# A change to a kernel

A Trainium2 kernel in raw Bass. Each change is traced through the code before it is run; then its result is given, and at the end why.

## The inputs

From the reference program:

~~~python
D_MODEL = 1024
BATCH = 1
SEQ = 512
DEPTH = 1
D_MIX = D_MODEL
N_MIXERS = 4
GROUP_W = D_MIX // N_MIXERS
HEAD_DIM = 64
N_HEADS_G = GROUP_W // HEAD_DIM
SSD_STATE = 128
SSD_CONV = 4
SSD_CHUNK = 128
RWKV_DECAY_LORA = 32
RWKV_A_LORA = 32
RWKV_GATE_LORA = 64
RWKV_GN_EPS = 64e-5
GLA_DK = GROUP_W // 2
GLA_HEAD_K = GLA_DK // N_HEADS_G
GLA_GATE_LORA = 16
GLA_GATE_TAU = 16.0
GLA_CHUNK = 64
MLSTM_CONV = 4
MLSTM_CHUNK = 64
N_EXPERTS = 32
TOP_K = 4
D_EXPERT = D_MODEL
SWIGLU_LIMIT = 7.0
SWIGLU_ALPHA = 1.702
EXPERT_BLOCK = 128
PLE_DIM = 256
DEEPNORM_ALPHA = (2 * DEPTH) ** 0.25
DEEPNORM_BETA = (8 * DEPTH) ** -0.25
LN_EPS = 1e-5
NORM_EPS = 1e-5
SSD_SPLITS = (GROUP_W, GROUP_W, SSD_STATE, SSD_STATE, N_HEADS_G)
RWKV_SPLITS = (GROUP_W, GROUP_W, GROUP_W, RWKV_DECAY_LORA, RWKV_A_LORA, RWKV_GATE_LORA)
GLA_SPLITS = (GLA_DK, GLA_DK, GROUP_W, GLA_GATE_LORA, GROUP_W)
MLSTM_SPLITS = (GROUP_W, GROUP_W, GROUP_W, N_HEADS_G, N_HEADS_G, GROUP_W)
DEPTH_2 = 2
def setup_inputs(seed=0):
    out = dict(first_inputs(seed))
    for name, value in second_inputs(seed + 1).items():
        if name != "x":
            out[name + "_2"] = value
    return out
def setup_inputs(seed=0):
    import zlib
    import numpy as np
    out = dict(_drawn_inputs(seed))
    spreads = {}
    factors = {'mlstm_i_b': 8.0,
     'da_lambda_2': 3.295,
     'da_norm_g_2': 21.443,
     'hg_lb_fwd_2': 8.0,
     'hg_lb_bwd_2': 8.0,
     'hg_norm_g_2': 29.585,
     'conv_b_2': 6.618,
     'mem_2': 3.163,
     'w_mem_kv_2': 3.192}
    for name, (base, spread) in spreads.items():
        noise = np.random.default_rng([zlib.crc32(name.encode()), seed]).standard_normal(out[name].shape)
        drawn = base * np.exp(spread * noise) if base else spread * noise
        out[name] = __import__('jax').numpy.asarray(drawn.astype(out[name].dtype))
    for name, factor in factors.items():
        out[name] = (out[name] * factor).astype(out[name].dtype)
    return out
~~~

## The kernel

This version passes the check below. Parts that the changes do not touch are left out, as marked.

~~~python
from contextlib import ExitStack, contextmanager
import numpy as np
import concourse.bass as bass
from concourse import mybir
F32 = mybir.dt.float32
I32 = mybir.dt.int32
F32R = mybir.dt.float32r
ALU = mybir.AluOpType
ACT = mybir.ActivationFunctionType
AX = mybir.AxisListType
P = 128
S = 512
# ... lines 13 to 138 left out
        sems = [ctx.enter_context(nc.semaphore(n)) for n in names]
# ... lines 140 to 146 left out
        sems = [ctx.enter_context(nc.semaphore(n)) for n in names]
# ... lines 148 to 284 left out
NORM_SEMS = ["x_mean", "x_centred", "x_squared", "x_var", "x_root", "x_inverse", "x_spread", "x_scaled", "x_biased",
             "x_high", "x_low"]
EARLY_SEMS = ["e_summed", "e_shift", "e_prepared", "e_centred", "e_squared"]
# ... lines 288 to 325 left out
        mm = K.nc.tensor.matmul(out[32 * c:32 * c + 32, 0:P], weight, sq[:, c * P:(c + 1) * P], start=False, stop=stop)
    return mm
class Norm:
    def __init__(self, K, x, gain, bias, mu, spare, sq, root, sems, high=None, low=None):
# ... lines 330 to 442 left out
def last_norm(K, x, gain, bias, out):
    nc = K.nc
    with ExitStack() as ctx:
        sq = K.sb(ctx, "sq", [P, DT, S])
        root = K.sb(ctx, "root", [P, P])
        with stage(nc, *NORM_SEMS, "stored") as (block, *sems):
# ... lines 449 to 466 left out
def transposes(K, items):
    nc = K.nc
    with ExitStack() as ctx:
        bank = K.ps(ctx, "bank", [P, 4, NT, P])
        with stage(nc, "turned", "taken_v", "taken_a") as (block, turned, taken_v, taken_a):
            @block.tensor
            def _(pe):
                for n, (src, dst) in enumerate(items):
# ... lines 475 to 480 left out
                    mm.then_inc(turned, 1)
            @block.vector
            def _(dve):
                for n, (src, dst) in enumerate(items):
                    if n % 2 == 0:
                        dve.wait_ge(turned, n + 1)
                        nc.vector.tensor_copy(dst, bank[:, n % 4, 0:src.shape[1] // P, 0:src.shape[0]]).then_inc(taken_v, 1)
            @block.scalar
            def _(act):
                for n, (src, dst) in enumerate(items):
                    if n % 2 == 1:
                        act.wait_ge(turned, n + 1)
# ... lines 493 to 554 left out
def recurrences(K, U, gate_up, g, bonus, y, memory):
    nc = K.nc
    L = [slice(c * P, (c + 1) * P) for c in range(NT)]
# ... lines 558 to 563 left out
    with ExitStack() as ctx:
# ... lines 565 to 594 left out
        names = ["own", "a_own", "picked", "logit", "r_mean", "turned", "v_taken", "a_ready", "g_abs", "g_exp", "g_log", "rows_ready",
# ... lines 596 to 604 left out
        with stage(nc, *names, *MEMORY_SEMS) as (block, *sems):
            memory.signals(sems[len(names):])
            (own, a_own, picked, logit, r_mean, turned, v_taken, a_ready, g_abs, g_exp, g_log, rows_ready,
# ... lines 608 to 630 left out
            def _(pe):
# ... lines 632 to 640 left out
                def turn(n):
# ... lines 642 to 645 left out
                    mm.then_inc(turned, 1)
# ... lines 647 to 831 left out
            def _(act):
                step = Own(act, a_own)
                def turned_part(n):
                    act.wait_ge(turned, n + 1)
# ... lines 836 to 1142 left out
def opening(K, a, x, y, U, lora, gate_up, g, bonus):
    nc = K.nc
    L = [slice(c * P, (c + 1) * P) for c in range(NT)]
# ... lines 1146 to 1150 left out
    with ExitStack() as c1:
# ... lines 1152 to 1178 left out
        py, pz, pzt = ([G[:, 2 * f + i, :].rearrange("p (h t) -> p h t", t=P) for i in range(2)] for f in range(3))
# ... lines 1180 to 1191 left out
        names = ["x_in0", "x_in1", "cols_in", "const_in", "loaded0", "loaded1", "x_high", "x_low", "high_ready", "low_ready", "product",
                 "taken", "own", "a_own", "mixed", "th_ready", "lora_out", "gates", "g_taken", "kk_sq", "kk_sum", "kk_root", "diffs",
                 "exps", "rk", "rk_sum", "bonus_ready", "keys_ready", "turned", "taken_v", "taken_a", "paired", "masked", "ident_in",
                 "level_ready", "y_ready", "y_taken", "z_ready", "x_ready", "pk_made", "pk_masked", "rhs_ready", "rhs_taken", "sa_ready",
                 "sa_taken", "contrib", "started_ready", "chunk_done", "convolved", "active"]
        with stage(nc, *names) as (block, *sems):
            (x_in0, x_in1, cols_in, const_in, loaded0, loaded1, x_high, x_low, high_ready, low_ready, product,
             taken, own, a_own, mixed, th_ready, lora_out, gates, g_taken, kk_sq, kk_sum, kk_root, diffs,
             exps, rk, rk_sum, bonus_ready, keys_ready, turned, taken_v, taken_a, paired, masked, ident_in,
# ... lines 1201 to 1218 left out
            def _(pe):
# ... lines 1220 to 1258 left out
                def turn(n):
# ... lines 1260 to 1269 left out
                    mm.then_inc(turned, 1)
# ... lines 1271 to 1397 left out
            def _(act):
# ... lines 1399 to 1407 left out
                def after(n):
                    act.wait_ge(product, n + 1)
                    if n == U_TILES - 10:
                        act.wait_ge(bonus_ready, 1)
                        act.wait_ge(turned, 2)
# ... lines 1413 to 1426 left out
                def turned_part(n):
                    act.wait_ge(turned, n + 1)
# ... lines 1429 to 1487 left out
            def _(dve):
# ... lines 1489 to 1504 left out
                def turned_part(n):
                    dve.wait_ge(turned, n + 1)
# ... lines 1507 to 1525 left out
                def conv(i, back):
                    u, name, t = CONVS[i]
                    turn = U[:, GOG + i % 2, :]
                    if back == 0:
                        dve.wait_ge(taken, IN_ORDER.index(u) + 1)
                        dve.wait_ge(turned, 2)
# ... lines 1532 to 1670 left out
def arrival(K, a, x, y, gates, kept, saved, gain, bias):
    nc = K.nc
    with ExitStack() as ctx:
# ... lines 1674 to 1704 left out
        names = [f"loaded{r}" for r in range(3)] + ["first_split_h",
            "parts", "parts_taken", "router_in", "b_in", "b_split_h", "b_split_l", "zeroed", "stored", "y_split_h", "y_split_l", "w_split_h", "w_split_l", "product",
            "taken", "own", "logits", "shifted", "exps", "turned", "tokens", "x_in0", "x_in1", "x_summed"]
        with stage(nc, *names, *NORM_SEMS) as (block, *sems):
            loaded = sems[:3]
            (first_split_h, parts, parts_taken, router_in, b_in, b_split_h, b_split_l, zeroed, stored, y_split_h, y_split_l, w_split_h, w_split_l, product,
             taken, own, logits, shifted, exps, turned, tokens, x_in0, x_in1, x_summed) = sems[3:len(names)]
# ... lines 1712 to 1748 left out
            def _(pe):
# ... lines 1750 to 1780 left out
                def turn(k):
# ... lines 1782 to 1785 left out
                    mm.then_inc(turned, 1)
# ... lines 1787 to 1800 left out
            def _(act):
# ... lines 1802 to 1816 left out
                for k in range(DT):
                    act.wait_ge(turned, k + 1)
# ... lines 1819 to 1884 left out
def mixture(K, a, x, gates, kept, saved, gain, shift):
# ... lines 1886 to 1888 left out
    with ExitStack() as ctx:
# ... lines 1890 to 1900 left out
        before = K.sb(ctx, "before", [P, NT - 1, EXPERTS])
# ... lines 1902 to 1930 left out
        with stage(nc, *[f"loaded{r}" for r in range(RAW)], "mask_ready", "placed", "few_ready", "number_ready", "g_high", "copied", "gates_turned",
                   "gates_taken", "late_ready", "late_turned", "late_taken", "spilled", "counted", "cleared", "step_done", "down_in", "over_ready", "bias_in", "w_high", "w_low", "used", "relu", "sigmoid",
                   "h_ready", "own", "turned", "t_high", "t_low", "sel_ready", "slots_ready", "idx_ready", "gathered",
                   "x_turned", "rows_high", "rows_low", "y_ready", "scattered", "trash_ready", "ones_ready", "spared", "issued", "returned", "paid",
                   "down_made", "down_added", *REST_SEMS, *EMBED_SEMS, *NORM_SEMS) as (block, *sems):
            loaded = sems[:RAW]
            n_own = len(sems) - len(REST_SEMS) - len(EMBED_SEMS) - len(NORM_SEMS)
            (mask_ready, placed, few_ready, number_ready, g_high, copied, gates_turned, gates_taken, late_ready, late_turned, late_taken, spilled, counted,
             cleared, step_done, down_in, over_ready, bias_in, w_high, w_low, used, relu, sigmoid, h_ready, own, turned, t_high, t_low, sel_ready, slots_ready,
# ... lines 1940 to 2019 left out
            def _(pe):
# ... lines 2021 to 2033 left out
                def turn(e, c, first):
# ... lines 2035 to 2041 left out
                    mm.then_inc(turned, 1)
# ... lines 2043 to 2113 left out
            def _(act):
# ... lines 2115 to 2130 left out
                def turned_high(e, c):
                    act.wait_ge(turned, e * 2 + (c + 1))
# ... lines 2133 to 2389 left out
class Embedding:
    def __init__(self, K, ctx, sems, a, x, gain, bias, acc, bank, mu, spare):
# ... lines 2392 to 2410 left out
        (self.p_in, self.v_in, self.p_split_h, self.p_split_l, self.v_split_h, self.v_split_l, self.e_made, self.e_taken, self.turned, self.added,
# ... lines 2412 to 2425 left out
    def tensor(self, pe):
# ... lines 2427 to 2440 left out
        def turn(k):
# ... lines 2442 to 2447 left out
            mm.then_inc(self.turned, 1)
# ... lines 2449 to 2515 left out
    def vector(self, dve):
# ... lines 2517 to 2522 left out
        for k in range(DT):
            dve.wait_ge(self.turned, k + 1)
# ... lines 2525 to 2582 left out
def mixers(K, a, layer, x, cs, sn, gain, bias):
# ... lines 2584 to 2586 left out
    with ExitStack() as ctx:
# ... lines 2588 to 2593 left out
        with ExitStack() as c1:
# ... lines 2595 to 2604 left out
                        late["da_parts"] = K.sb(c2, "da_parts", [P, 2, H, S], F32R)
                    if name == "sums":
                        late["ahead_0"] = K.sb(c2, "ahead", [P, 2, D], F32R)
                    if name == "z0":
                        late["ahead_1"] = K.sb(c2, "ahead", [P, 2, D], F32R)
                    if name == "dv":
                        late["positions"] = K.sb(c2, "positions", [P, S], I32)
                quad[name] = K.sb(c1, name, [P, H, S])
            ends = K.sb(c1, "ends", [P, H, NT])
            lb = K.sb(c1, "lb", [P, 3, 2, H])
            eps = K.sb(c1, "eps", [P, 2])
            neglam = K.sb(c1, "neglam", [P, 2])
            pr = K.sb(c1, "pr", [64, 2])
            top = K.sb(c1, "top", [P, 2, 2])
            total = K.sb(c1, "total", [P, 2, 2])
            mtop = K.sb(c1, "mtop", [P, 2, 2])
            mtotal = K.sb(c1, "mtotal", [P, 2, 2])
            acc = K.ps(c1, "acc", [P, 2, 512])
            L = K.ps(c1, "lev", [P, 4, 512])
            X0 = K.mu
            X1 = K.spare
            kk = [quad["hff"], quad["hfb"]]
            q, b, att, vt, hout = quad["hq"], quad["sums"], quad["att"], quad["vt"], quad["hout"]
            z = [quad["z0"], quad["z1"], quad["z2"]]
            dq, dk, dv = quad["dq"], quad["dk"], quad["dv"]
            dvt, hgate, mx, dout = quad["hff"], quad["hfb"], quad["hq"], quad["sums"]
            prob, mem_kv, mout = quad["z0"], quad["vt"], quad["z1"]
            hsq, hsd, dsq = quad["z1"], quad["z2"][:, 0, :], quad["z2"][:, 0:2, :]
            dsd = quad["z2"][:, 2, :].rearrange("p (h t) -> p h t", t=P)
            xsq = [quad["z0"], quad["z1"]]
            dparts = late["da_parts"]
            ahead, given = K.ahead, 0 if K.ahead is None else FIRST_TILES
            queries = quad["hq"][:, :, :].rearrange("p h s -> p (h s)")
            totals = quad["sums"][:, :, :].rearrange("p h s -> p (h s)")
            next_raw = [queries[:, 0:D], queries[:, D:2 * D], totals[:, 0:D]]
            next_high = [late["ahead_0"][:, 1, :], late["ahead_1"][:, 0, :], late["ahead_1"][:, 1, :]]
            pos, angle, turns = late["positions"], dk[:, 0, :], dk[:, 1, :]
            attt = att[:, :, :].rearrange("p h s -> p (h s)")
            pT = attt[:, 0:1024].rearrange("p (a t q) -> p a t q", a=2, q=P)
            mvt = attt[:, 1024:2048].rearrange("p (t c) -> p t c", t=2)
            kv_k = mem_kv[:, 0:2, :].rearrange("p a (h m) -> p (a h) m", m=MEM)
            kv_v = mem_kv[:, 2:4, :].rearrange("p a (h m) -> p (a h) m", m=MEM)
            att4 = att[:, :, :].rearrange("p c (h t) -> p c h t", t=P)
            kt4 = z[0][:, :, :].rearrange("p c (h m) -> p c h m", m=P)
            vt3, dvt3 = vt, dvt
            probs = prob[:, :, :].rearrange("p (a c) s -> p a c s", a=2)
            mprobs = mem_p[:, :].rearrange("p (a m) -> p a m", m=MEM)
            mT = turned_t[:, :].rearrange("p (a t q) -> p a t q", a=2, q=P)
            flat = lambda t: t[:, :, :].rearrange("p h s -> p (h s)")
            destination = ([kk[0][:, t, :] for t in range(4)] + [q[:, t, :] for t in range(4)] + [hout[:, t, :] for t in range(4)]
                           + [kk[1][:, t, :] for t in range(4)] + [dq[:, t, :] for t in range(4)] + [dk[:, t, :] for t in range(4)]
                           + [dv[:, t, :] for t in range(4)] + [mx[:, t, :] for t in range(3)] + [hgate[:, t, :] for t in range(4)] + [mx[:, 3, :]])
            def y_high_tile(t):
                return yh[:, t, :] if t < DT else dparts[:, 0, t - DT, :]
            def y_low_tile(t):
                return yl[:, t, :] if t < DT else dparts[:, 1, t - DT, :]
            def unit_width(n):
                return D if n < NTILE else 6 * P
            def raw_of(n):
                return ahead[n][0] if n < given else raw[:, n % 3, 0:unit_width(n)]
            def high_of(n):
                return ahead[n][1] if n < given else wh[:, n % 3, 0:unit_width(n)]
            def bank_of(n):
                return L[:, 3, :] if n == 2 else acc[:, n % 2 if n < 30 else 0, :]
            def order(d):
                return list(range(NT - 1, -1, -1)) if d else list(range(NT))
            def half_of(i):
                return 4 << (i - 1)
            def query_side(ap, i, d):
                return ap.rearrange("p g (n two m) -> p g n two m", two=2, m=half_of(i))[:, :, :, 0 if d else 1, :]
            def masked(mask, i, d, wide):
                m = mask.bitcast(I32).rearrange("p (n two m) -> p n two m", two=2, m=half_of(i))[:, :, 0 if d else 1, :]
                return m.unsqueeze(1).to_broadcast([P, wide, 64 // half_of(i), half_of(i)])
            def blocks(t, m):
                return t[:, :, :].rearrange("p h (n m) -> p (h n) m", m=m)
            names = ["loaded0", "loaded1", "loaded2", "mem_in", "high_ready", "low_ready", "product", "taken", "lam_prod", "lam_sum",
                     "lam_exp", "own", "lb_diff", "lb_ready", "gate_in", "clamped", "logs", "k_ready", "q_ready", "offset", "decay",
                     "decayed", "matched", "kept", "v_turned", "v_taken", "k_turned", "k_taken", "contrib", "state_ready",
                     "chunk_done", "put_f", "put_b", "cleared", "rot_done", "rot_used", "roped", "dv_turned", "dv_taken",
                     "h_squared", "h_mean", "h_root", "h_inverse", "h_spread", "d_inverse", "d_spread", "g_ready", "h_normed", "h_gated", "a_scored", "a_max", "a_exps", "a_mixed", "a_turned",
# ... lines 2685 to 2691 stand in the diff
                 decayed, matched, kept, v_turned, v_taken, k_turned, k_taken, contrib, state_ready,
                 chunk_done, put_f, put_b, cleared, rot_done, rot_used, roped, dv_turned, dv_taken,
                 h_squared, h_mean, h_root, h_inverse, h_spread, d_inverse, d_spread, g_ready, h_normed, h_gated, a_scored, a_max, a_exps, a_mixed, a_turned,
# ... lines 2695 to 2701 stand in the diff
                x_low = norm.low_ready
                loaded = [loaded0, loaded1, loaded2]
                steps = [(h, j) for h in range(H) for j in range(NT)]
                @block.sync
                def _(sp):
                    if given:
                        sp.dma_start(raw[:, 0, :], a["w_in_2"][layer][TILE_AT[3]]).then_inc(loaded[0], 16)
                        sp.dma_start(raw[:, 1, :], a["w_in_2"][layer][TILE_AT[4]]).then_inc(loaded[1], 16)
                        sp.dma_start(raw[:, 2, :], a["w_in_2"][layer][TILE_AT[5]]).then_inc(loaded[2], 16)
                    for n in range(2 * given, NTILE + len(OUT_UNITS)):
                        if n >= 3:
                            sp.wait_ge(low_ready, n - 2)
                        if n >= NTILE:
                            t, f = OUT_UNITS[n - NTILE]
                            src = a["w_out_2"][layer][t][:, f * 6 * P:(f + 1) * 6 * P]
                        else:
                            src = a["w_in_2"][layer][TILE_AT[n]]
                        sp.dma_start(raw[:, n % 3, 0:unit_width(n)], src).then_inc(loaded[n % 3], 16)
                        if n == 1 and layer == 0:
                            sp.dma_start(pos[:, :], a["positions_2"].to_broadcast([P, S])).then_inc(positions_in, 16)
                        if n == T_MX + 3:
                            sp.wait_ge(chunk_done, 8)
                            sp.dma_start(mem_kv[:, :, :].rearrange("p h (a m) -> p (h a) m", m=MEM), a["mem_kv"][layer]).then_inc(mem_in, 16)
                    for u in range(FIRST_TILES):
                        n = NTILE + len(OUT_UNITS) + u
                        sp.wait_ge(low_ready, n - 2)
                        sp.dma_start(next_raw[u], a["w_up_2"][layer][u // 2][:, u % 2 * D:(u % 2 + 1) * D]).then_inc(loaded[n % 3], 16)
                @block.gpsimd
                def _(pool):
                    if given:
                        pool.wait_ge(low_ready, given)
                    nc.gpsimd.memset(att[:, :, :], 0.0).then_inc(cleared, 1)
                    pool.wait_ge(chunk_done, 4)
                    nc.gpsimd.memset(att[:, :, :], 0.0).then_inc(cleared, 1)
                @block.tensor
                def _(pe):
                    def room_for(n):
                        if n >= 31:
                            pe.wait_ge(taken, n)
                        elif n >= 2:
                            pe.wait_ge(taken, n - 1)
                    def tile(n, half=None):
                        o = bank_of(n)
                        ks = range(DT) if half is None else range(4 * half, 4 * half + 4)
                        if not half:
                            pe.wait_ge(high_ready, n + 1 - given)
                            room_for(n)
                        for k in ks:
                            c = slice(k * P, (k + 1) * P)
                            nc.tensor.matmul(o, wh[:, n % 3, c], high[:, k, :], start=(k == 0), stop=False)
                            nc.tensor.matmul(o, wh[:, n % 3, c], low[:, k, :], start=False, stop=False)
                        if not half:
                            pe.wait_ge(low_ready, n + 1)
                        for k in ks:
                            c = slice(k * P, (k + 1) * P)
                            mm = nc.tensor.matmul(o, wl[:, n % 2, c], high[:, k, :], start=False, stop=(k == DT - 1))
                        if half != 0:
                            mm.then_inc(product, 1)
                    def first_tiles():
                        for k in range(DT):
                            c = slice(k * P, (k + 1) * P)
                            pe.wait_ge(norm.high_ready, k + 1)
                            for n in range(FIRST_TILES):
                                if k == 0 and n >= given:
                                    pe.wait_ge(high_ready, n + 1)
                                nc.tensor.matmul(bank_of(n), high_of(n)[:, c], high[:, k, :], start=(k == 0), stop=False)
                            pe.wait_ge(x_low, k + 1)
                            for n in range(FIRST_TILES):
                                nc.tensor.matmul(bank_of(n), high_of(n)[:, c], low[:, k, :], start=False, stop=False)
                        for n in range(FIRST_TILES):
                            pe.wait_ge(low_ready, n + 1)
                            for k in range(DT):
                                c = slice(k * P, (k + 1) * P)
                                mm = nc.tensor.matmul(bank_of(n), wl[:, n % 2, c], high[:, k, :], start=False, stop=(k == DT - 1))
                            mm.then_inc(product, 1)
                    def lam():
                        pe.wait_ge(lam_prod, 1)
                        nc.tensor.matmul(X1[:, 0:2], K.c("ones", 64), pr[:, :], start=True, stop=True).then_inc(lam_sum, 1)
                    def turn_values(t):
                        pe.wait_ge(taken, T_I + t + 1)
                        if t:
                            pe.wait_ge(v_taken, t)
                        for c in range(NT):
                            mm = nc.tensor.transpose(X0[:, c * P:(c + 1) * P], hout[:, t, c * P:(c + 1) * P], K.c("ident"))
# ... lines 2786 to 2798 stand in the diff
                        zq = query_side(zz[:, :, :], i, d)
                        n64 = 64 // half_of(i)
                        pe.wait_ge(decayed, 14 * d + 2 + 2 * i)
                        pe.wait_ge(kept, 14 * d + (4 if i < 3 else 2 * i))
                        for j in (0, 1):
                            for cc in (0, 1):
# ... lines 2805 to 2812 stand in the diff
                            pe.wait_ge(decayed, 14 * d + 13)
                            pe.wait_ge(kept, 14 * d + 12)
                        bank = (L[:, 0, :], L[:, 1, :], X0[:, :], L[:, 0, :])[h]
                        if h == 2 and d == 0:
                            pe.wait_ge(v_taken, 4)
                        if h == 3:
                            pe.wait_ge(k_taken, 4 * d + 1)
                        for c in range(NT):
                            mm = nc.tensor.transpose(bank[:, c * P:(c + 1) * P], z[2][:, h, c * P:(c + 1) * P], K.c("ident"))
                        mm.then_inc(k_turned, 1)
                    def contributions(d):
                        pe.wait_ge(k_taken, 4 * d + 4)
                        for i in range(3):
                            c = order(d)[i]
                            bank = (L[:, 0, :], L[:, 1, :], X0[:, :])[i]
                            for h in range(H):
                                mm = nc.tensor.matmul(bank[:, h * P:(h + 1) * P], kt4[:, c, h, :], vt3[:, c, h * P:(h + 1) * P],
                                                      start=True, stop=True)
                            mm.then_inc(contrib, 1)
                    def chunk(d, i):
                        c = order(d)[i]
                        s = slice(c * P, (c + 1) * P)
                        if i == 0:
                            pe.wait_ge(kept, 14 * d + 14)
                            pe.wait_ge(decayed, 14 * d + 14)
                        else:
                            pe.wait_ge(state_ready, 3 * d + i)
                        for h in range(H):
                            o = L[:, (2, 3, 0, 1)[i], h * P:(h + 1) * P]
                            if i:
                                r = (i - 1) * P
                                nc.tensor.matmul(o, kk[d][:, h, r:r + P], z[1][:, h, s], start=True, stop=False)
                            mm = nc.tensor.matmul(o, vt3[:, c, h * P:(h + 1) * P], att4[:, c, h, :], start=(i == 0), stop=True)
                        mm.then_inc(chunk_done, 1)
                    def rot(i):
                        pe.wait_ge(taken, T_DQ + i + 1)
                        pe.wait_ge(rot_used, i) if i else pe.wait_ge(lam_exp, 1)
                        src = dq if i < 4 else dk
                        nc.tensor.matmul(X1[:, :], K.c("rot"), src[:, i % 4, :], start=True, stop=True).then_inc(rot_done, 1)
                    def turn_dv(t):
                        pe.wait_ge(taken, T_DV + t + 1)
                        if t == 0:
                            pe.wait_ge(rot_used, 8)
                        if t == 1:
                            pe.wait_ge(state_ready, 6)
                        if t >= 2:
                            pe.wait_ge(dv_taken, t - 1)
                        for c in range(NT):
                            mm = nc.tensor.transpose((X1, X0)[t % 2][:, c * P:(c + 1) * P], dv[:, t, c * P:(c + 1) * P], K.c("ident"))
                        mm.then_inc(dv_turned, 1)
                    def token_means(bank, squares, at):
                        for c in range(NT):
                            mm = nc.tensor.matmul(bank[32 * c:32 * c + 32, at * P:(at + 1) * P], K.c("mean128", P, 0, 32), squares[:, c * P:(c + 1) * P],
                                                  start=True, stop=True)
                        return mm
                    def token_spread(bank, root):
                        for c in range(NT):
                            row = K.c("ident")[:, 32 * c:32 * c + 1].to_broadcast([P, P])
                            mm = nc.tensor.matmul(bank[:, c * P:(c + 1) * P], row, root, start=True, stop=True)
                        return mm
                    def h_means():
                        pe.wait_ge(h_squared, 1)
                        for h in range(H):
                            mm = token_means(L[:, 0, :], hsq[:, h, :], h)
                        mm.then_inc(h_mean, 1)
                    def h_spreads():
                        pe.wait_ge(h_inverse, 1)
                        for h in range(H):
                            token_spread(L[:, h, :], hsd[:, h * P:(h + 1) * P]).then_inc(h_spread, 1)
                    def scores(n):
                        h, j = steps[n]
                        if n == 0:
                            pe.wait_ge(roped, 8)
                        if n < 2:
                            pe.wait_ge(h_normed, 2 * n + 2)
                        if n >= 2:
                            pe.wait_ge(a_exps, 2 * (n - 1))
                        for c in (0, 1):
                            r = slice(64 * c, 64 * c + 64)
                            mm = nc.tensor.matmul(L[:, 2 * (n % 2) + c, :], dq[r, h, j * P:(j + 1) * P], dk[r, h, :], start=True, stop=True)
# ... lines 2893 to 3082 left out
                def _(act):
# ... lines 3084 to 3111 left out
                    def far(d, i):
                        zz = z[(i + 1) % 3]
                        act.wait_ge(offset, 13 * d + 1 + 2 * i)
                        nc.scalar.activation(zz[:, :, :], zz[:, :, :], ACT.Exp).then_inc(decay, 1)
# ... lines 3116 to 3197 left out
                    if layer == 0:
                        act.wait_ge(turned, 1)
                        nc.scalar.activation(sn[:, :], angle, ACT.Sin).then_inc(rope_ready, 1)
                        nc.scalar.activation(cs[:, :], turns, ACT.Sin).then_inc(rope_ready, 1)
# ... lines 3202 to 3330 left out
                def _(dve):
# ... lines 3332 to 3350 left out
                    def rope_quarter():
                        step(nc.vector.scalar_tensor_tensor(turns, angle, -1.0, angle, ALU.mult, ALU.max))
                        nc.vector.tensor_scalar(turns, turns, -1.0, float(np.pi / 2), ALU.mult, ALU.add).then_inc(turned, 1)
# ... lines 3354 to 3381 left out
                    def far(d, i):
                        half = half_of(i)
                        bb, zz = blocks(b, 2 * half), blocks(z[(i + 1) % 3], 2 * half)
# ... lines 3385 to 3391 left out
                        nc.vector.tensor_tensor(zz[:, :, qs], bb[:, :, qs], wide, ALU.subtract).then_inc(offset, 1)
                        nc.vector.tensor_tensor(zz[:, :, ks], wide, bb[:, :, ks], ALU.subtract).then_inc(offset, 1)
# ... lines 3394 to 3399 left out
                    def weigh(d, i):
                        half = half_of(i)
                        zz, qq, kb = blocks(z[(i + 1) % 3], 2 * half), blocks(q, 2 * half), blocks(kk[d], 2 * half)
                        qs, ks = (slice(0, half), slice(half, 2 * half)) if d else (slice(half, 2 * half), slice(0, half))
                        dve.wait_ge(decay, 10 * d + 2 + i)
                        nc.vector.tensor_tensor(zz[:, :, qs], qq[:, :, qs], zz[:, :, qs], ALU.mult).then_inc(decayed, 1)
                        nc.vector.tensor_tensor(zz[:, :, ks], kb[:, :, ks], zz[:, :, ks], ALU.mult).then_inc(decayed, 1)
# ... lines 3407 to 3452 left out
                        nc.vector.tensor_tensor(o, o, L[:, (2, 3, 0, 1)[i], :].rearrange("p (h m) -> p h m", m=P), ALU.add).then_inc(put_b, 1)
                    def rope(i):
                        o = (dq if i < 4 else dk)[:, i % 4, :]
                        if i == 0 and layer == 0:
                            dve.wait_ge(rope_ready, 2)
                        dve.wait_ge(rot_done, i + 1)
                        nc.vector.tensor_tensor(turned_t[:, :], X1[:, :], sn[:, :], ALU.mult).then_inc(rot_used, 1)
                        step(nc.vector.tensor_tensor(o, o, cs[:, :], ALU.mult))
                        dve.wait_ge(rot_used, i + 1)
                        nc.vector.tensor_tensor(o, o, turned_t[:, :], ALU.add).then_inc(roped, 1)
                        dve.wait_ge(roped, i + 1)
                    def maxima(n):
                        dve.wait_ge(a_scored, n + 1)
                        if n >= 2:
                            dve.wait_ge(a_exps, 2 * (n - 1))
                        step(nc.vector.tensor_reduce(top[:, n % 2, 0:2], L[:, 2 * (n % 2):2 * (n % 2) + 2, :], AX.X, ALU.max, negate=True))
                        nc.vector.tensor_scalar(top[:, n % 2, 0:2], top[:, n % 2, 0:2], 0.125, None, ALU.mult).then_inc(a_max, 1)
                    def mix(n):
                        dve.wait_ge(a_exps, 2 * (n + 1))
                        step(nc.vector.reciprocal(total[:, n % 2, 0:2], total[:, n % 2, 0:2]))
                        p0, p1 = probs[:, n % 2, 0, :], probs[:, n % 2, 1, :]
                        step.go(nc.vector.tensor_scalar(total[:, n % 2, 1:2], total[:, n % 2, 1:2], neglam[:, 0:1], None, ALU.mult))
                        step(nc.vector.tensor_scalar(p0, p0, total[:, n % 2, 0:1], None, ALU.mult))
                        nc.vector.scalar_tensor_tensor(p0, p1, total[:, n % 2, 1:2], p0, ALU.mult, ALU.add).then_inc(a_mixed, 1)
                    def mem_maxima(n):
                        dve.wait_ge(m_scored, n + 1)
                        if n >= 2:
                            dve.wait_ge(m_exps, n - 1)
                        step(nc.vector.tensor_reduce(mtop[:, n % 2, 0:1], acc[:, 1, 0:MEM], AX.X, ALU.max, negate=True))
                        nc.vector.tensor_scalar(mtop[:, n % 2, 0:1], mtop[:, n % 2, 0:1], P ** -0.5, None, ALU.mult).then_inc(m_max, 1)
                    def mem_mix(n):
                        dve.wait_ge(m_exps, n + 1)
                        step(nc.vector.reciprocal(mtotal[:, n % 2, 0:1], mtotal[:, n % 2, 0:1]))
                        nc.vector.tensor_scalar(mprobs[:, n % 2, :], mprobs[:, n % 2, :], mtotal[:, n % 2, 0:1], None, ALU.mult).then_inc(m_mixed, 1)
                    def h_norm(h):
                        dve.wait_ge(h_spread, h + 1)
                        nc.vector.scalar_tensor_tensor(hout[:, h, :], hout[:, h, :], K.col("hg_norm_g_2", layer), L[:, h, :], ALU.mult, ALU.mult).then_inc(h_normed, 1)
                    def h_gate(h):
                        dve.wait_ge(g_ready, 1)
                        dve.wait_ge(h_normed, h + 1)
                        nc.vector.tensor_tensor(hout[:, h, :], hout[:, h, :], hgate[:, h, :], ALU.mult).then_inc(h_gated, 1)
                    def d_recip(i):
                        dve.wait_ge(d_root, i + 1)
                        r = dsd[:, (0, 2, 3)[i]:(2, 3, 4)[i], :]
                        nc.vector.reciprocal(r, r).then_inc(d_inverse, 1)
                    def d_norm(h):
                        dve.wait_ge(d_spread, h + 1)
                        spread = acc[:, 0, :] if h < 3 else X1[:, :]
                        nc.vector.scalar_tensor_tensor(dout[:, h, :], dout[:, h, :], K.col("da_norm_g_2", layer), spread, ALU.mult, ALU.mult).then_inc(d_normed, 1)
                    def y_low(src, t, n):
                        dve.wait_ge(yh_ready, n + 1)
                        nc.vector.tensor_tensor(y_low_tile(t), src, y_high_tile(t), ALU.subtract).then_inc(yl_ready, 1)
                    def out_take(t):
                        dve.wait_ge(product, NTILE + OUT_UNITS.index((t, 1)) + 1)
                        dve.wait_ge(norm.biased, t + 1)
                        nc.vector.scalar_tensor_tensor(x[:, t, :], x[:, t, :], ALPHA2, L[:, t % 4, :], ALU.mult, ALU.add).then_inc(w_taken, 1)
                    lf = K.col("da_lambda_2", 4 * layer, 64, 4).rearrange("p (a b) -> p a b", b=2)
                    nc.vector.tensor_tensor(pr[:, :], lf[:, :, 0], lf[:, :, 1], ALU.mult).then_inc(lam_prod, 1)
                    for i, name in enumerate(("hg_lb_fwd_2", "hg_lb_bwd_2")):
                        nc.vector.tensor_tensor(lb[:, 0, i, :], K.col(name, H, P, H), K.col(name, 0, P, H), ALU.subtract).then_inc(lb_diff, 1)
                    nc.vector.memset(eps[:, 0:1], 1e-6).then_inc(eps_ready, 1)
                    nc.vector.memset(eps[:, 1:2], 1e-6 / share ** 2).then_inc(eps_ready, 1)
                    if layer:
                        norm.dve_early(dve)
                    else:
                        norm.dve(dve, mean_made=True)
                    low_part(0)
                    low_part(1)
                    if layer == 0:
                        rope_angle()
                    low_part(2)
                    dve.wait_ge(lb_ready, 1)
                    step(nc.vector.tensor_scalar(lb[:, 1, :, :], lb[:, 0, :, :], -1.0, 1.0, ALU.mult, ALU.add))
                    if layer == 0:
                        rope_turns()
                    low_part(3)
                    if layer == 0:
                        rope_rest()
                    low_part(4)
                    if layer == 0:
# ... lines 3533 to 3538 stand in the diff
                    low_part(6)
                    accumulate(0)
                    near(0)
                    low_part(7)
                    far(0, 1)
                    low_part(8)
                    low_part(9)
                    weigh0(0)
                    low_part(10)
                    weigh(0, 1)
                    keep0(0)
                    far(0, 2)
                    low_part(11)
                    far(0, 3)
                    weigh(0, 2)
                    keep(0, 1)
                    low_part(12)
                    far(0, 4)
                    weigh(0, 3)
                    keep(0, 2)
                    low_part(13)
                    far(0, 5)
                    weigh(0, 4)
                    keep(0, 3)
                    low_part(14)
                    weigh(0, 5)
                    keep(0, 4)
                    to_end(0)
                    low_part(15)
                    weigh_ends(0)
                    low_part(16)
                    keep(0, 5)
                    clamp(1)
                    low_part(17)
                    state(0, 0)
                    state(0, 1)
                    state(0, 2)
                    accumulate(1)
                    low_part(18)
                    near(1)
                    low_part(19)
                    far(1, 1)
                    low_part(20)
                    weigh0(1)
                    weigh(1, 1)
                    low_part(21)
                    keep0(1)
                    far(1, 2)
                    rope(0)
                    low_part(22)
                    far(1, 3)
                    weigh(1, 2)
                    keep(1, 1)
                    rope(1)
                    low_part(23)
                    far(1, 4)
                    weigh(1, 3)
                    keep(1, 2)
                    rope(2)
                    low_part(24)
                    far(1, 5)
                    weigh(1, 4)
                    keep(1, 3)
                    rope(3)
                    low_part(25)
                    weigh(1, 5)
                    low_part(26)
                    keep(1, 4)
                    to_end(1)
                    rope(4)
                    weigh_ends(1)
                    rope(5)
                    low_part(27)
                    keep(1, 5)
                    rope(6)
                    low_part(28)
                    state(1, 0)
                    state(1, 1)
                    state(1, 2)
                    rope(7)
# ... lines 3619 to 3687 left out
def feed_forward(K, a, layer, x, gain, bias):
# ... lines 3689 to 3694 left out
    with ExitStack() as ctx:
# ... lines 3696 to 3711 left out
        with stage(nc, "loaded0", "loaded1", "loaded2", "high_ready", "low_ready", "product", "centre", "sides", "silu", "full", "done",
                   "done_low", "taken", *EARLY_SEMS, *NORM_SEMS) as (block, *sems):
            loaded = sems[:3]
            high_ready, low_ready, product, centre, sides, silu, full, done, done_low, taken = sems[3:13]
            norm = Norm(K, x, gain, bias, K.mu[:, :], K.spare[:, :], None, cv[:, 0, 0:P], sems[13 + len(EARLY_SEMS):], high, low)
            early = Early(K, x, 7, K.mu[:, :], K.spare[:, :], lambda j: sq[:, j, :], sems[13:13 + len(EARLY_SEMS)])
# ... lines 3718 to 3968 left out
~~~

## The check

Each version is built for the chip and then run in the instruction-level simulator with its race detector on. The run must end, and the outputs must be finite and agree with the reference within bounds. A version can fail by a data race, a semaphore race, a deadlock, NaN or inf, wrong values, a read of memory that it has not written, or a refusal by the build. The simulator fills memory that was never written with NaN and refuses most reads of bytes that still belong to an earlier tile.

## Change 1, to the kernel above

~~~diff
--- before.py
+++ after.py
@@ -2685,7 +2685,7 @@
                      "a_gathered", "a_summed", "a_stored", "m_scored", "m_max", "m_exps", "m_mixed", "m_turned", "m_gathered",
                      "m_summed", "m_stored", "d_squared", "d_mean", "d_root", "d_normed",
                      "mv_turned", "mv_taken", "yh_ready", "yl_ready", "eps_ready", "w_taken", "positions_in",
-                     "turned", "rope_ready"] + EARLY_SEMS + NORM_SEMS
+                     "turned", "rope_ready", "lev_cleared"] + EARLY_SEMS + NORM_SEMS
             with stage(nc, *names) as (block, *sems):
                 (loaded0, loaded1, loaded2, mem_in, high_ready, low_ready, product, taken, lam_prod, lam_sum,
                  lam_exp, own, lb_diff, lb_ready, gate_in, clamped, logs, k_ready, q_ready, offset, decay,
@@ -2695,7 +2695,7 @@
                  a_gathered, a_summed, a_stored, m_scored, m_max, m_exps, m_mixed, m_turned, m_gathered,
                  m_summed, m_stored, d_squared, d_mean, d_root, d_normed,
                  mv_turned, mv_taken, yh_ready, yl_ready, eps_ready, w_taken, positions_in,
-                 turned, rope_ready), norm_sems = sems[:-len(NORM_SEMS) - len(EARLY_SEMS)], sems[-len(NORM_SEMS):]
+                 turned, rope_ready, lev_cleared), norm_sems = sems[:-len(NORM_SEMS) - len(EARLY_SEMS)], sems[-len(NORM_SEMS):]
                 early = Early(K, x, 6, K.mu[:, :], K.spare[:, :], lambda j: kk[j // 4][:, j % 4, :], sems[-len(NORM_SEMS) - len(EARLY_SEMS):-len(NORM_SEMS)])
                 norm = Norm(K, x, gain, bias, X0[:, :], X1[:, :], lambda j: xsq[j // 4][:, j % 4, :], turned_t[:, 0:P],
                             norm_sems, high, low)
@@ -2786,13 +2786,15 @@
                         mm.then_inc(v_turned, 1)
                     def round0(d):
                         pe.wait_ge(decayed, 14 * d + 2)
+                        pe.wait_ge(lev_cleared, 1)
                         if d:
                             pe.wait_ge(state_ready, 3)
                             pe.wait_ge(put_f, 4)
                         for c in range(NT):
-                            s = slice(c * P, (c + 1) * P)
                             for h in range(H):
-                                mm = nc.tensor.matmul(L[:, c, h * P:(h + 1) * P], z[1][:, h, s], z[0][:, h, s], start=True, stop=True)
+                                for r in (0, 64):
+                                    s, g = slice(c * P + r, c * P + r + 64), h * P + r
+                                    mm = nc.tensor.matmul(L[r:r + 64, c, g:g + 64], z[1][:, h, s], z[0][:, h, s], start=True, stop=True)
                             mm.then_inc(matched, 1)
                     def level(d, i):
                         zz = z[(i + 1) % 3]
@@ -2805,8 +2807,16 @@
                                 c = 2 * j + cc
                                 for h in range(H):
                                     g = (cc * H + h) * 64
-                                    mm = nc.tensor.matmul(L[:, 2 * (i % 2) + j, g:g + 64], zz[:, h, c * P:(c + 1) * P],
-                                                          zq[:, h, c * n64:(c + 1) * n64, :], start=True, stop=True)
+                                    if i == 5:
+                                        r = 64 * d
+                                        mm = nc.tensor.matmul(L[r:r + 64, 2 * (i % 2) + j, g:g + 64], zz[:, h, c * P + r:c * P + r + 64],
+                                                              zq[:, h, c:c + 1, :], start=True, stop=True)
+                                        continue
+                                    for side in (0, 1):
+                                        r, b0 = 64 * side, c * n64 + side * n64 // 2
+                                        mm = nc.tensor.matmul(L[r:r + 64, 2 * (i % 2) + j, g + 32 * side:g + 32 * side + 32],
+                                                              zz[:, h, c * P + r:c * P + r + 64], zq[:, h, b0:b0 + n64 // 2, :],
+                                                              start=True, stop=True)
                             mm.then_inc(matched, 1)
                     def turn_keys(d, h):
                         if h == 0:
@@ -3533,6 +3543,7 @@
                         rope_quarter()
                     low_part(5)
                     clamp(0)
+                    nc.vector.memset(L[:, 0:3, :], 0.0).then_inc(lev_cleared, 1)
                     dve.wait_ge(lam_exp, 1)
                     step(nc.vector.tensor_tensor(neglam[:, 0:1], neglam[:, 1:2], neglam[:, 0:1], ALU.subtract))
                     step(nc.vector.tensor_scalar(neglam[:, 0:1], neglam[:, 0:1], lam_init, None, ALU.subtract))
~~~

### Trace

**Step 1. The hunks in order.**
- Hunks 1 and 2 append `"lev_cleared"` to the stage's names and to the unpacking tuple, just before the early and norm slices.
- Hunk 3, `round0`: adds `pe.wait_ge(lev_cleared, 1)`. Each 128×128 product per (c, h) becomes two 64×64 products at rows `r:r+64`, columns `h*P+r`, in bank c of `L`.
- Hunk 4, `level`: each 128×64 product becomes two 64×32 products for i = 1..4, and one 64×64 product for i = 5. The banks are still `2*(i%2)+j`.
- Hunk 5, vector queue: `memset(L[:, 0:3, :], 0.0)` after `clamp(0)`, incrementing `lev_cleared`.

**Step 2. Names and counts.** The list gains one name at its end and the tuple gains one at the same place. `sems[:-len(NORM_SEMS) - len(EARLY_SEMS)]` therefore still unpacks evenly, and the early and norm slices count from the end. -style count aside, the list has roughly ninety own names plus 16, so it is under the 256 on the core, of which some are reserved.

**Step 3. Can the new wait hang or be met wrongly?** The only increment is the memset's, by 1. It stands in the vector queue before `weigh0(0)`. `round0(0)` already waits on `pe.wait_ge(decayed, 2)`. With 14 increments of `decayed` per direction and `weigh` waiting on later decays, those two come from `weigh0(0)`, which the vector queue reaches after the memset. The memset itself waits on nothing beyond `clamp(0)`, so no cycle is added. For d = 1 the value is still 1 and the wait passes at once. Only one increment can meet it.

**Step 4. Is the memset legal, and does it collide?** VectorE may write PSUM with a 4-byte dtype. `L` comes from `K.ps(c1, "lev", [P, 4, 512])` with no dtype named. The helper is left out, but the matmul results put there are fp32. The write covers 128 partitions × 3 banks × 2 KiB.

Could TensorE or ScalarE be in banks 0 to 2 at that moment? `bank_of(n)` returns `L[:, 3, :]` for n = 2 and a bank of `acc` otherwise. `lam` uses X1 and `turn_values` uses X0. `Norm` and `Early` are handed `K.mu` and `K.spare`. The printed users of banks 0 to 2 are `round0`, `level`, `turn_keys`, `contributions`, `chunk`, the h means and spreads, `scores` and `out_take`, all needing `round0` or later state. A PSUM collision needs the same bank and quadrant, and tile 2's bank 3 is outside the memset. The following PE writes are held by `lev_cleared`, an increment attached to the memset itself.

**Step 5. `round0` by hand.** At c = 0, h = 0, r = 0: s = 0:64, g = 0, weight `z[1][:, 0, 0:64]` is [128, 64], moving operand [128, 64], output rows 0:64, columns 0:64. At r = 64: s = 64:128, rows 64:128, columns 64:128. At c = 3, h = 3, r = 64: s = 448:512, g = 448, output columns 448:512 of bank 3. Shapes agree, and the end 512 is the bank's end. Output partitions starting at 0 and 64 are legal column tiles. Both use all 128 contraction rows, so they are not different row tiles, and the Trainium skill allows different column tiles in one bank.

Does any wanted entry fall outside the two diagonal blocks? `half_of(1)` is 4, and levels 1 to 5 pair halves of 4, 8, 16, 32 and 64. So round 0 owes only pairs within groups of 4, all inside a 64 block. The old full product held unwanted entries too, so its consumer had to reject them.

**Step 6. `level`, i = 1 to 4.** For i = 1, half = 4 and n64 = 16. At c = 0, side 0 takes keys 0:64 and query blocks 0:8, which is 8 × 4 = 32 columns. Side 1 takes keys 64:128, b0 = 0 + 16 // 2 = 8, blocks 8:16, columns g+32:g+64. Each block spans 8 tokens, so blocks 0 to 7 are tokens 0 to 63 and match the keys.

For i = 3, n64 = 4: at c = 2, side 1, b0 = 8 + 2 = 10, blocks 10:12 of 32 tokens, tokens 320:384, and keys c*P+64 = 320:384. For i = 4, n64 = 2: at c = 3, side 1, b0 = 7, block 7 is tokens 448:512, keys 448:512. Column order is the old one, since old columns ran through blocks c·n64 upward.

**Step 7. `level`, i = 5.** half = 64 and n64 = 1, hence the special branch. `query_side` picks the second half for d = 0, so keys are the first: r = 0, keys c*P:c*P+64, rows 0:64. For d = 1 queries are the first half and r = 64 gives the second-half keys. `zq[:, h, c:c+1, :]` has 64 columns, matching `g:g+64`. The `continue` leaves `mm` as the last matmul, at h = 3, cc = 1. `mm.then_inc(matched, 1)` stays outside the inner loops, so `matched` counts are unchanged. MATMULs complete in program order by the Trainium skill, so one increment on the last covers both halves.

**Step 8. Who wrote the bytes that `keep` still reads?** `keep0` and `keep` are left out. If they read full rows, they now read places no new matmul writes. Banks 0 to 2 have the memset. Bank 3 is absent from `L[:, 0:3, :]`: is it bare? Tile 2 writes all of `L[:, 3, :]`, 128 rows × 512 columns, in `first_tiles` (three entries in `next_raw`, three preloads). So bank 3 holds finite projections.

Level 1 (banks 2, 3) finds the memset, tile data or round 0. Level 2 (banks 0, 1) finds the memset or round 0. Levels 3 to 5 find earlier levels as well. For d = 1 the banks also hold key transposes, contributions and chunk sums, all finite.

Data left by an earlier clear of the written bits remains readable: `first_mm` clears bits, not data. Every new matmul has `start=True`, so none accumulates onto leftovers.

**Step 9. Can leftovers enter the result?** `masked` bitcasts the mask to I32 and `att` is zeroed before each direction by `cleared`, which fits predicated copies. The unseen bodies cannot be quoted. The old products had unwanted values in exactly these places: cross-block pairs, and for i = 5 the query-half rows. A passing consumer therefore excludes them or does not read them. Finite leftovers also survive a multiplication by zero.

**Step 10. Orders on reused banks.** Level 1's wait is `kept >= 14d+4`, after the four chunks of round 0. Level 3's is 14d+6, after level 1's two. Write footprints only shrink, so no new overlap arises. Older PE writes precede `matched` by completion order, and the memset precedes it through `lev_cleared`.

**Step 11. Weighing.** No fault was found. The riskiest new access is the masked read of off-block places in bank 3, which the memset skips. It is closed by `return L[:, 3, :] if n == 2`, whose full-bank write comes earlier. What remains uncertain is the unseen `keep0` and `keep`. The forecast is that the version will pass.

Verdict before the run: it passes the check (chance of passing: 87 in 100).

### Result

The version passed the check. It also gave the right result on a Trainium2 chip.

## Why change 1 passed

A near version read memory that it had not written, or went out of bounds:

~~~text
RuntimeError: Attempt to read data for psum tensor lev_189 (id: 16) accessed memory that's potentially conflicting with
  - pu_122 (line 172, 
~~~

From that version to this one:

~~~diff
--- before.py
+++ after.py
@@ -2686,5 +2686,5 @@
                      "m_summed", "m_stored", "d_squared", "d_mean", "d_root", "d_normed",
                      "mv_turned", "mv_taken", "yh_ready", "yl_ready", "eps_ready", "w_taken", "positions_in",
-                     "turned", "rope_ready"] + EARLY_SEMS + NORM_SEMS
+                     "turned", "rope_ready", "lev_cleared"] + EARLY_SEMS + NORM_SEMS
             with stage(nc, *names) as (block, *sems):
                 (loaded0, loaded1, loaded2, mem_in, high_ready, low_ready, product, taken, lam_prod, lam_sum,
@@ -2696,5 +2696,5 @@
                  m_summed, m_stored, d_squared, d_mean, d_root, d_normed,
                  mv_turned, mv_taken, yh_ready, yl_ready, eps_ready, w_taken, positions_in,
-                 turned, rope_ready), norm_sems = sems[:-len(NORM_SEMS) - len(EARLY_SEMS)], sems[-len(NORM_SEMS):]
+                 turned, rope_ready, lev_cleared), norm_sems = sems[:-len(NORM_SEMS) - len(EARLY_SEMS)], sems[-len(NORM_SEMS):]
                 early = Early(K, x, 6, K.mu[:, :], K.spare[:, :], lambda j: kk[j // 4][:, j % 4, :], sems[-len(NORM_SEMS) - len(EARLY_SEMS):-len(NORM_SEMS)])
                 norm = Norm(K, x, gain, bias, X0[:, :], X1[:, :], lambda j: xsq[j // 4][:, j % 4, :], turned_t[:, 0:P],
@@ -2787,4 +2787,5 @@
                     def round0(d):
                         pe.wait_ge(decayed, 14 * d + 2)
+                        pe.wait_ge(lev_cleared, 1)
                         if d:
                             pe.wait_ge(state_ready, 3)
@@ -3543,4 +3544,5 @@
                     low_part(5)
                     clamp(0)
+                    nc.vector.memset(L[:, 0:3, :], 0.0).then_inc(lev_cleared, 1)
                     dve.wait_ge(lam_exp, 1)
                     step(nc.vector.tensor_tensor(neglam[:, 0:1], neglam[:, 1:2], neglam[:, 0:1], ALU.subtract))
~~~

`round0` and `level` now write only the wanted blocks of `L`. In `round0`, with r = 0, rows 64:128 of columns g:g+64 get nothing. The places left out must still belong to `lev` when the Vector queue reads a bank.

Two lines ensure that. `nc.vector.memset(L[:, 0:3, :], 0.0).then_inc(lev_cleared, 1)` writes banks 0 to 2 in full, and `pe.wait_ge(lev_cleared, 1)` keeps the first block products behind it. Bank 3 is covered by projection tile 2, through `return L[:, 3, :] if n == 2`: all 128 rows and 512 columns.

The near version differs by exactly the semaphore, the wait and the memset. Its message says a read of `lev_189` touched memory "potentially conflicting with" `pu_122`, which is likely an earlier stage's PSUM tensor whose bytes `lev` had not fully overwritten. The read is likely in `keep0`, whose body is not printed.

The rule comes from the check and the message: most reads of bytes that still belong to an earlier tile are refused. That the off-block values do not enter the result is shown by the passing run and the chip run; the selecting lines are left out. The near version on a chip: not run.

The trace in hindsight. The forecast was right, for the right cause. Step 8 decided it: it asked who wrote the bytes still read, and closed banks 0 to 2 with the memset and bank 3 with tile 2.

Step 2 is false in "roughly ninety own names": the list holds 79 with `lev_cleared`, and 95 with the 11 norm and 5 early names, still under the 256 on the core, of which some are reserved. Step 4's list of printed users of banks 0 to 2 is incomplete: `maxima`, `h_norm` and the addition that increments `put_b` also read `L`. They are Vector instructions, so the answer about TensorE and ScalarE stands.

Steps 3, 8 and 9 rested on the left-out bodies of `weigh0`, `keep0` and `keep`. The result settles that the off-block values do no harm in the tested run. The near message settles that reads do reach places the block products leave unwritten.

To carry over. When matmuls are cut down to the wanted blocks of a PSUM bank whose reader may still take in the whole bank, check bank by bank that some earlier, ordered write by the same tensor covers the places the blocks leave out.
